# A change to a kernel

A Trainium2 kernel in raw Bass. Each change is traced through the code before it is run; then its result is given, and at the end why.

## The inputs

From the reference program:

~~~python
D_MODEL = 1024
BATCH = 1
SEQ = 256
DEPTH = 2
CHUNK = 64
N_A_LAYERS = DEPTH // 2
N_B_LAYERS = DEPTH - N_A_LAYERS
EPS = 1e-6
MA_HEADS = 8
MA_QK = 64
MA_V = D_MODEL // MA_HEADS
MA_CONV = 4
MA_QK_COLS = 2 * MA_HEADS * MA_QK
MA_PROJ = MA_QK_COLS + 2 * D_MODEL + 2 * MA_HEADS
SB_HEADS = 16
SB_DIM = D_MODEL // SB_HEADS
SB_BLOCK = 128
PEER_HEADS = 8
PEER_NKEYS = 128
PEER_EXPERTS = PEER_NKEYS * PEER_NKEYS
PEER_QDIM = 256
PEER_TOPK = 16
PEER_BLOCK = 128
N_EVEN = (DEPTH + 1) // 2
N_ODD = DEPTH // 2
DIFF_HEADS = 4
DIFF_QK_DIM = 64
DIFF_V_DIM = 2 * DIFF_QK_DIM
ATTN_Q_BLOCK = 128
MOBA_HEADS = 4
MOBA_HEAD_DIM = 128
MOBA_BLOCK = 256
MOBA_TOPK = 3
MOBA_Q_CHUNK = 64
DIFF_QK_W = DIFF_HEADS * 2 * DIFF_QK_DIM
DIFF_V_W = DIFF_HEADS * DIFF_V_DIM
MOBA_W = MOBA_HEADS * MOBA_HEAD_DIM
HY_IN_W = 2 * DIFF_QK_W + DIFF_V_W + 3 * MOBA_W
HY_MIX_W = DIFF_V_W + MOBA_W
GLA_HEADS = 4
GLA_K_W = D_MODEL // 2
GLA_V_W = D_MODEL
GLA_DK = GLA_K_W // GLA_HEADS
LN_EPS = 1e-5
def setup_inputs(seed=0):
    out = dict(first_inputs(seed))
    for name, value in second_inputs(seed + 1).items():
        if name != "x":
            out[name + "_2"] = value
    return out
def setup_inputs(seed=0):
    import zlib
    import numpy as np
    out = dict(_drawn_inputs(seed))
    spreads = {}
    factors = {'ada_b': 3.009,
     'norm_mix_g': 5.918,
     'norm_ffn_g': 4.028,
     'ma_hnorm_g': 7.322,
     'kv_ada_b': 8.0,
     'kv_norm_g': 7.892,
     'k_norm_g': 8.0,
     'sb_q_norm_g': 8.0,
     'diff_lambda_2': 2.998,
     'diff_subln_2': 30.19,
     'gla_b_gate_2': 8.0,
     'gla_norm_2': 26.594}
    for name, (base, spread) in spreads.items():
        noise = np.random.default_rng([zlib.crc32(name.encode()), seed]).standard_normal(out[name].shape)
        drawn = base * np.exp(spread * noise) if base else spread * noise
        out[name] = jnp.asarray(drawn.astype(out[name].dtype))
    for name, factor in factors.items():
        out[name] = (out[name] * factor).astype(out[name].dtype)
    return out
~~~

## The kernel

This version passes the check below. Parts that the changes do not touch are left out, as marked.

~~~python
import math
import numpy as np
import concourse.bass as bass
from concourse import mybir
from concourse.alu_op_type import AluOpType as ALU
from contextlib import ExitStack
D = 1024
T = 256
TB = T // 128
RING = 4
SPLITS = 4
EPS = 1e-6
# ... lines 13 to 23 left out
FIRST = {}
POS, ADA_POS, KINDS, BOUNDS = [], [], [], []
for _name, _pattern, _n in SEGMENTS:
    FIRST[_name] = len(POS)
    BOUNDS.append((_pattern, len(KINDS), len(KINDS) + len(_pattern) * _n))
    for _kind in _pattern * _n:
        (POS if _kind == "s" else ADA_POS).append(len(KINDS))
# ... lines 31 to 34 left out
NORMS = {"mix0": (0, 0, 1), "ffn0": (1, 3, 4), "kv": (2, 8, 9), "mix1": (3, 6, 7), "ffn1": (4, 11, 12)}
# ... lines 36 to 42 left out
STEP_AT = [j for j in range(52, 125) if (j - 52) % 8 != 7]
STEPS_BY = [sum(at <= j for at in STEP_AT) for j in range(128)]
# ... lines 45 to 50 stand in the diff
    return 16 * (pos // RING + 1)
def stride(positions, first, step, times):
    d = positions[first + step] - positions[first]
    assert d % RING == 0 and all(positions[first + step * i] == positions[first] + d * i for i in range(times))
    return d
def build(nc, io, out):
# ... lines 57 to 59 left out
    fp16 = mybir.dt.float16
# ... lines 61 to 64 left out
    with ctx:
        def sem(name):
            return ctx.enter_context(nc.semaphore(name))
        def sbuf(name, shape, dtype=fp32):
            return ctx.enter_context(nc.sbuf_tensor(name, shape, dtype))
# ... lines 70 to 76 stand in the diff
        with nc.sbuf_tensor("step_places", [128, 2, 2, 4, 128], fp16) as step_places, nc.sbuf_tensor("pick_parts", [128, 64, 2, 4, 2], fp16) as pr_parts:
            pass
        hidden = sbuf("hidden_split", [128, 3, 2, T], fp32r)
        mods = sbuf("mods", [128, ADA_ROWS, 8])
# ... lines 81 to 92 stand in the diff
        normed_low = arena[:, 0:2 * D].rearrange("p (c t) -> p c t", t=T)
        normed_tok = arena[:, 3 * D:5 * D].rearrange("p (c t) -> p c t", t=T)
        HIGH, REST = 0, 1
        class Place:
            def __init__(self, start=COMMON, end=ROUTE + 768):
                self.at, self.end = start, end
            def __call__(self, *shape, parts=128):
                n = int(np.prod(shape))
                v = arena[0:parts, self.at:self.at + n]
# ... lines 102 to 105 left out
                elif len(shape) == 3:
                    v = v.rearrange("p (a b c) -> p a b c", b=shape[1], c=shape[2])
                elif len(shape) == 4:
                    v = v.rearrange("p (a b c d) -> p a b c d", b=shape[1], c=shape[2], d=shape[3])
                return v
        class Chain:
            def __init__(self, eng, name):
                self.eng, self.sem, self.n = eng, sem(name), 0
            def __call__(self, *instructions):
# ... lines 115 to 117 left out
                self.eng.wait_ge(self.sem, self.n)
        after_dve = Chain(dve, "dve_step_done")
# ... lines 120 to 122 left out
        consts_in = sem("consts_in")
# ... lines 124 to 152 left out
        split_ready = sem("weight_split_ready")
        x_split_ready = sem("hT_split_ready")
        activated_ready = sem("activated_ready")
        product_ready = sem("product_ready")
        halves_summed = sem("wide_halves_summed")
        halves_copied = sem("second_halves_copied")
        hidden_high = sem("hidden_high_ready")
        hidden_ready = sem("hidden_ready")
# ... lines 161 to 166 stand in the diff
                mm = pe.matmul(out_, stationary(s_part), moving(m_part), start=start and n == 0, stop=stop and n == 2,
                               skip_group_check=True)
            return mm
        def wide_passes(bank, stationary, moving, start, stop):
            pe.matmul(ps[:, bank, :].rearrange("p (k t) -> p k t", k=2), stationary(HIGH), moving, start=start, stop=stop, skip_group_check=True)
            return pe.matmul(ps[:, bank, 0:T], stationary(REST), moving[:, HIGH, :], start=False, stop=stop, skip_group_check=True)
        def first_of(bank):
            return ps[:, bank, 0:T]
        def second_of(bank):
            return ps[:, bank, T:2 * T]
        def splits_until(eng, n):
            eng.wait_ge(split_ready, n)
        def high(n, i=0, step=1):
            d = stride(POS, n, step, 2) if not isinstance(i, int) else 0
            act.wait_ge(tile_full[slot(POS[n])], i * (16 * d // RING) + full(POS[n]))
            if n >= SPLITS:
                act.wait_ge(tiles_used, i * step + (n - SPLITS + 1))
            act.activation(wsplit[:, n % SPLITS, HIGH, :], ring[:, slot(POS[n]), :], ACT.Copy).then_inc(high_ready, 1)
# ... lines 185 to 187 left out
        def rest(eng, n, i=0, step=1):
            eng.wait_ge(high_ready, i * step + (n + 1))
            w = wsplit[:, n % SPLITS]
            eng.tensor_tensor(w[:, REST, :], ring[:, slot(POS[n]), :], w[:, HIGH, :].bitcast(fp32), ALU.subtract).then_inc(split_ready, 1)
# ... lines 192 to 215 left out
        def lin_rows(n0, bank, turn=None, tail=False, split=None, split0=0, between=None, bank_free=None, rows_of=lambda part, c: hTsplit[:, part, c, :]):
            def tile(c, tb, halves=(0, 1)):
                if tb in (None, 0):
                    pe.wait_ge(split_ready, n0 + c + 1)
# ... lines 220 to 235 left out
            def piece(n, tb, lo, hi):
                c = 8 - TAIL + n
                if tb == 0 and lo == 0:
                    if split is not None:
                        pe.wait_ge(split, split0 + c + 1)
                    pe.wait_ge(split_ready, n0 + c + 1)
# ... lines 242 to 253 left out
        def lin_cols(n, dst, i=0, step=1, turn=None, moving=hTsplit):
            pe.wait_ge(split_ready, i * step + (n + 1))
# ... lines 256 to 260 left out
        def first_two_cols(n, dst, second, turn):
            w, w2 = wsplit[:, n % SPLITS], wsplit[:, (n + 1) % SPLITS]
            pe.wait_ge(split_ready, n + 1)
# ... lines 264 to 273 left out
            pe.wait_ge(split_ready, n + 2)
# ... lines 275 to 277 left out
        def first_two_wide(n, bank, bank2, turn):
            w, w2 = wsplit[:, n % SPLITS], wsplit[:, (n + 1) % SPLITS]
            pe.wait_ge(split_ready, n + 1)
# ... lines 281 to 289 left out
            pe.wait_ge(split_ready, n + 2)
# ... lines 291 to 295 left out
        def gate_w_act(src):
            act.activation(gate_w(HIGH), src, ACT.Copy).then_inc(gate_w_high, 1)
        def gate_w_dve(n, src):
            dve.wait_ge(gate_w_high, n + 1)
            dve.tensor_tensor(gate_w(REST), src, gate_w(HIGH).bitcast(fp32), ALU.subtract).then_inc(gate_w_ready, 1)
# ... lines 301 to 340 left out
        def turn_act(n):
            for c0, c1 in CHUNK_GROUPS:
                act.wait_ge(turned, 4 * n + c0 // 2 + 1)
                act.activation(hTsplit[:, HIGH, c0:c1], turned_group(c0, c1), ACT.Copy).then_inc(turned_out, 1)
# ... lines 345 to 374 left out
        def rms_act(k, n0=None):
            def square(tb, at, columns):
                act.activation(tok[:, tb, columns], x[:, tb, columns], ACT.Square, accum_out=ss[:, at:at + 1]).then_inc(squares_ready, 1)
            def root(tb, squares, at, bias):
                act.wait_ge(squares_ready, squares_count(k) + squares)
                act.activation(std[:, tb:tb + 1], ss[:, at:at + 1], ACT.Sqrt, scale=1.0 / D, bias=bias).then_inc(rms_std, 1)
# ... lines 381 to 411 left out
        def residual_dve(k, gate_k, gate, done_tiles, n0, rms=None, bank=0, scale=1.0):
# ... lines 413 to 415 left out
            def added(tb, columns):
                return dve.tensor_tensor(x[:, tb, columns], x[:, tb, columns], tok[:, tb, columns], ALU.add)
# ... lines 418 to 426 left out
            added(0, high_).then_inc(x_half, 1)
            dve.wait_ge(rows_done, 3 * k + 3)
            gated(1, low)
            added(1, low).then_inc(x_third, 1)
# ... lines 431 to 435 left out
            added(1, slice(512, 768)).then_inc(x_third, 1)
            added(1, slice(768, D)).then_inc(x_ready, 1)
# ... lines 438 to 465 left out
        def ln_sum_dve(tb, columns, bank=0):
# ... lines 467 to 472 left out
        def ln_part_dve(tb, half, bank=0):
# ... lines 474 to 481 left out
        def layer_norm_dve(k, done_tiles, n0, bank=0):
# ... lines 483 to 501 left out
        def affine_steps_dve(k, turn):
# ... lines 503 to 507 left out
            def plus(tb):
                after_dve(dve.tensor_tensor(x[:, tb], x[:, tb], rows[:, 1], ALU.add))
                if tb:
                    dve.memset(stat[:, 252:253], 0.0).then_inc(x_affine, 1)
# ... lines 512 to 547 left out
        def ada_first_dve(a, acc):
            dve.wait_ge(tile_full[slot(ADA_POS[a])], full(ADA_POS[a]))
# ... lines 550 to 555 left out
        def ada_dve(a, products):
            row, c = divmod(a, 8)
            dve.wait_ge(tile_full[slot(ADA_POS[a])], full(ADA_POS[a]))
# ... lines 559 to 578 left out
        def silu_row_act(bank):
            act.wait_ge(silu_spread, 1)
            act.activation(silu_row[:], ps[:, bank:bank + 2, :].rearrange("p a b -> p (a b)"), ACT.Copy).then_inc(silu_row_ready, 1)
        def scale_dve(norm):
            k, _, scale = NORMS[norm]
            dve.wait_ge(mod_ready, scale + 1)
# ... lines 585 to 594 left out
        def gate_down0_sp():
            sp.wait_ge(ada_used, 104)
            gate_in_sp(1, edge_b)
# ... lines 598 to 600 left out
        def gate_peer1_sp():
            sp.wait_ge(pr_built, 2 * STEPS)
            gate_in_sp(3, edge_b)
# ... lines 604 to 610 left out
        def gate_act(k, bank, dst):
            act.wait_ge(gate_spread, 1)
            act.activation(dst, ps[:, bank:bank + 2, :].rearrange("p a b -> p (a b)"), ACT.Copy).then_inc(gate_ready, 1)
        PAIRS = 6
        def up_bank(j):
            return 2 + j if j < 2 else 4 + j % 3
        def up_tile(j):
# ... lines 618 to 624 stand in the diff
                if wait:
                    pe.wait_ge(activated_ready, i * PAIRS + (jbefore + j - 2))
                w = wsplit[:, (n0 + p) % SPLITS]
                for c in range(8):
                    chunk_split(turn, c)
                    if j == n - 1:
                        mm = passes(first_of(up_bank(j)), lambda part: w[:, part, c * 128:(c + 1) * 128], lambda part: hTsplit[:, part, c, :], c == 0, c == 7)
# ... lines 632 to 634 left out
            def down(j, p, i, start):
                split_wait(n0, p, i)
                pe.wait_ge(hidden_ready, i * PAIRS + (jbefore + j + 1))
                w = wsplit[:, (n0 + p) % SPLITS]
# ... lines 639 to 643 left out
            def piece(m, tb, lo, hi):
# ... lines 645 to 648 left out
                return down_part(j, wsplit[:, (n0 + p) % SPLITS], tb, lo, hi, m == TAIL - 1)
# ... lines 650 to 664 left out
        def dense_act(n0, n, jbefore, pbefore):
            def split_high(p, i):
                high(n0 + p, i, 2 * PAIRS)
            def second_half(j, i, wait):
# ... lines 669 to 671 left out
                if j == n - 1:
                    act.activation(activated[:, j % 3, :], first_of(up_bank(j)), ACT.Relu).then_inc(halves_copied, 1)
                else:
                    act.activation(activated[:, j % 3, :], second_of(up_bank(j)), ACT.Copy).then_inc(halves_copied, 1)
            def hidden_top(j, i, wait):
# ... lines 677 to 679 left out
                act.activation(hidden[:, j % 3, HIGH, :], activated[:, j % 3, :], ACT.Copy).then_inc(hidden_high, 1)
# ... lines 681 to 701 left out
        def dense_dve(n0, n, jbefore, pbefore, beside):
            def split_rest(p, i):
                rest(dve, n0 + p, i, 2 * PAIRS)
            def summed(j, i):
                dve.wait_ge(halves_copied, i * PAIRS + (halves_before + pbefore + j + 1))
                a = activated[:, j % 3, :]
                dve.tensor_tensor(a, a, first_of(up_bank(j)), ALU.add).then_inc(activated_ready, 1)
# ... lines 709 to 735 left out
            dve.wait_ge(halves_copied, halves_before + pbefore + n)
            dve.tensor_tensor(last, last, last, ALU.mult).then_inc(product_ready, 1)
            hidden_rest(n - 1, 0)
            dve.memset(stat[:, 251:252], 0.0).then_inc(activated_ready, 1)
# ... lines 740 to 879 left out
        def mlstm_act():
# ... lines 881 to 883 left out
            act.activation(ml_gate_w(HIGH), ml_gate_src(), ACT.Copy).then_inc(gate_w_high, 1)
# ... lines 885 to 888 left out
            act.activation(ml_lnf, ml_lnf, ACT.Exp, scale=-1.0).then_inc(ml_gate_act, 1)
            act.wait_ge(ml_gate_act, F_EXP)
            act.activation(ml_lnf, ml_lnf, ACT.Ln, bias=1.0).then_inc(ml_gate_act, 1)
            def tap(c):
                act.wait_ge(tiles_used, ML_T + c + 1)
                act.activation(ml_y[:, c % 2, :], ps[:, QK_BANK[c], 0:T], ACT.Copy, scale=ml_conv_w[:, c, 3:4]).then_inc(ml_tap, 1)
# ... lines 895 to 915 left out
            act.activation(ml_cols, ps[:, 6, 0:16].rearrange("p (a h) -> p a h", a=2), ACT.Copy).then_inc(ml_cols_ready, 1)
# ... lines 917 to 924 left out
            def out_high(h):
# ... lines 926 to 928 left out
                act.activation(mlstm_out(HIGH, h), ml_x[:, h % 2], ACT.Copy).then_inc(ml_xh, 1)
# ... lines 930 to 934 left out
            act.activation(ml_nm, ml_sum, ACT.Exp, scale=-1.0).then_inc(ml_gate_act, 1)
# ... lines 936 to 939 left out
            for tb in range(TB):
                act.activation(ml_v[:, tb], ps[:, 2 * tb:2 * tb + 2, :].rearrange("p a b -> p (a b)"), ACT.Copy).then_inc(ml_v_r, 1)
            highs_act(ML_T + 17, 2)
            for h in range(8):
# ... lines 944 to 949 left out
                act.activation(ml_th[:, h % 2], ps[:, 6 + h % 2, 0:T], ACT.Tanh, scale=0.5).then_inc(ml_th_r, 1)
# ... lines 951 to 965 left out
        def mlstm_dve():
            dve.wait_ge(silu_c_ready, 1)
            for a in range(16):
# ... lines 969 to 981 left out
                elif a == 9:
# ... lines 983 to 985 left out
                    dve.tensor_tensor(ml_gate_w(REST), ml_gate_src(), ml_gate_w(HIGH).bitcast(fp32), ALU.subtract).then_inc(gate_w_ready, 1)
# ... lines 987 to 1046 left out
            def out_rest(h):
                dve.wait_ge(ml_xh, h + 1)
                dve.tensor_tensor(mlstm_out(REST, h), ml_x[:, h % 2], mlstm_out(HIGH, h).bitcast(fp32), ALU.subtract).then_inc(ml_out, 1)
# ... lines 1050 to 1086 left out
            rest(dve, ML_O + 6)
            scale_dve("ffn0")
# ... lines 1089 to 1095 stand in the diff
        BLOCKS = ((0, 2, 16, 0), (2, 2, 8, 32), (4, 12, 4, 48))
        assert all(any(a0 <= a < a0 + na and b < nb for a0, na, nb, _ in BLOCKS) for a in range(16) for b in range(16) if (a + 1) * (b + 1) <= 16)
        PAIRS_KEPT = 96
        pr_cand, pr_c2 = pr(TB, 8, PAIRS_KEPT), pr(TB, PAIRS_KEPT)
        pr_g, pr_e = pr(TB, 8, 16), pr(TB, 8, 16)
        pr_pos, pr_half = pr(TB, 8, 16).bitcast(u32), pr(2, TB * 128).bitcast(u32)
        pr_halff = ps[:, 0, :].rearrange("p (n a c) -> p n a c", n=2, a=TB)
        pr_eq = pr(2, TB * 128, 16)
        pr_block, pr_mix = pr(3, TB * 128), pr(2, TB * 128)
        pr_shift, pr_mask = pr(TB * 128).bitcast(u32), pr(TB * 128).bitcast(u32)
        pr_sel = pr(2, TB, 128)
        pr_sum = pr(2, TB * 8)
        pr_iota = edge_a[:, 0:64].bitcast(fp16)
        pr_places = edge_a[:, 64:64 + 2 * T].bitcast(fp16).rearrange("p (q n a d) -> p q n a d", n=2, a=4, d=2)
# ... lines 1110 to 1116 stand in the diff
             "onehots_ready", "weighted_onehots_ready", "routing_built", "done_tiles_weighted",
             "routing_kept", "tile_weighted"))
        def step_weights(q):
            return ps[:, q % 3, :].rearrange("p (a j) -> p a j", a=STEP)
        def with_step(j):
# ... lines 1122 to 1129 stand in the diff
            if not isinstance(i, int):
                return acts_late[:, :, bass.ds(i * BODY + (j - EARLY), 1)].rearrange("p t a -> p (t a)")
            return acts_early[:, :, j] if j < EARLY else acts_late[:, :, j - EARLY]
# ... lines 1133 to 1141 stand in the diff
            def score(s):
                pe.wait_ge(pr_q_out, 16 * l + s + 1)
                if s >= 2:
                    pe.wait_ge(pr_s_out, 16 * l + s - 1)
                for tb in range(TB):
                    mm = pe.matmul(ps[:, 2 + s % 2, tb * 128:(tb + 1) * 128], pr_q[:, s % 2, tb * 128:(tb + 1) * 128],
                                   pr_sk[:, s % 2, :], start=True, stop=True)
                mm.then_inc(pr_scored, 1)
            first_two_cols(tq, ps[:, 0, 0:T], ps[:, 1, 0:T], turn)
            pe.wait_ge(pr_par, 32 * (l + 1))
# ... lines 1152 to 1156 left out
            def up(j):
                if j >= 3:
                    pe.wait_ge(activated_ready, 128 * l + j - 2)
                if j - 3 >= FIRST_STEP:
                    pe.wait_ge(pr_weighted, weighted_count(l, j - 3))
                if wide(j):
                    pe.wait_ge(split_ready, tu + j + 1)
                    w = wsplit[:, (tu + j) % SPLITS]
# ... lines 1165 to 1196 left out
            def down(j, i=0, start=False):
                pe.wait_ge(split_ready, i * BODY + (td + j + 1))
# ... lines 1199 to 1205 left out
            def piece(m, tb, lo, hi):
                j = 128 - TAIL + m
                if tb == 0 and lo == 0:
                    pe.wait_ge(split_ready, td + j + 1)
# ... lines 1210 to 1223 left out
        def peer_act(l, turn, norm, scaled):
            tq, tu, td = FIRST[f"peer{l}q"], FIRST[f"up{l}"], FIRST[f"down{l}"]
# ... lines 1226 to 1228 left out
            def scores_out(s):
# ... lines 1230 to 1232 left out
                act.activation(pr_s[:, s % 2], ps[:, 2 + s % 2, 0:T].rearrange("p (a n) -> p a n", a=2), ACT.Copy).then_inc(pr_s_out, 1)
            for s in range(16):
                act.wait_ge(tiles_used, tq + s + 1)
                if s >= 2:
                    act.wait_ge(pr_scored, 16 * l + s - 1)
                act.activation(pr_q[:, s % 2, :], ps[:, s % 2, 0:T], ACT.Copy).then_inc(pr_q_out, 1)
# ... lines 1239 to 1247 stand in the diff
                    act.activation(acts(j), acts(j), ACT.Gelu).then_inc(activated_ready, 1)
                    return
                kept, bank = STEP * STEPS_BY[j], ps[:, 4 + j % 3]
                if kept:
                    step = act.activation(bank[:, 0:kept], bank[:, 0:kept], ACT.Gelu)
# ... lines 1253 to 1259 stand in the diff
                act.activation(hidden[:, j % 3, HIGH, :], acts(j, i), ACT.Copy).then_inc(hidden_high, 1)
            def hidden_first(j):
# ... lines 1262 to 1264 left out
            def keep(q):
                act.wait_ge(pr_routed, STEPS * l + q + 1)
                act.activation(acts_late[:, STEP * q:STEP * q + STEP, STEP_AT[q] - EARLY:], step_weights(q)[:, :, STEP_AT[q]:], ACT.Copy).then_inc(pr_kept, 1)
# ... lines 1268 to 1270 left out
            for j in range(128):
# ... lines 1272 to 1280 left out
                if j == HEAD + 3:
                    act.wait_ge(pr_cols_t, l + 1)
                    for n in range(2):
                        src = ps[:, 2, T * n:T * n + T].rearrange("p (q a) -> p q a", a=STEP).unsqueeze(3).broadcast_to([128, STEPS, STEP, 2])
                        act.activation(pr_places[:, :, n], src, ACT.Copy).then_inc(pr_cols_out, 1)
# ... lines 1286 to 1299 left out
        def peer_dve(l, turn):
            tq, tu, td = FIRST[f"peer{l}q"], FIRST[f"up{l}"], FIRST[f"down{l}"]
            norm_turn_dve(turn, normed_low)
            rests_dve(tq)
            dve.wait_ge(pr_par, 32 * (l + 1))
# ... lines 1305 to 1311 left out
                both(lambda tb: dve.max_index(idx(tb)[:, 8:16], val(tb)[:, 8:16], spare(tb)))
            for s in range(16):
# ... lines 1314 to 1320 stand in the diff
                    last = dve.tensor_tensor(pr_cand[:, tb, :, at:at + na * nb].rearrange("p h (a b) -> p h a b", b=nb),
                                             v[:, :, 0, a0:a0 + na].unsqueeze(3).broadcast_to([128, 8, na, nb]),
# ... lines 1323 to 1340 left out
            first = pr_halff[:, 0].rearrange("p a c -> p (a c)")
            after_dve(dve.scalar_tensor_tensor(out=first, in0=m1, scalar=-2.0, in1=first, op0=ALU.mult, op1=ALU.add))
            after_dve(dve.scalar_tensor_tensor(out=first, in0=m2, scalar=-6.0, in1=first, op0=ALU.mult, op1=ALU.add))
            for n in range(2):
                idx = pr_idxf.rearrange("p t (h a) k -> p t h a k", a=2)[:, :, :, n, :]
# ... lines 1346 to 1351 left out
            dve.wait_ge(pr_exp, l + 1)
            after_dve(dve.tensor_reduce(pr_sum[:, 0], e, AX.X, ALU.add))
# ... lines 1354 to 1365 stand in the diff
                dve.wait_ge(activated_ready, 128 * l + STEP_AT[q])
                early, late = acts_early[:, tokens, :], acts_late[:, tokens, 0:STEP_AT[q] - EARLY]
                dve.tensor_tensor(early, early, g[:, :, 0:EARLY], ALU.mult)
                dve.tensor_tensor(late, late, g[:, :, EARLY:STEP_AT[q]], ALU.mult).then_inc(pr_routed, 1)
            def weigh_tile(j):
                n = STEP * STEPS_BY[j]
                dve.wait_ge(activated_ready, 128 * l + j + 1)
                dve.wait_ge(pr_kept, STEPS * l + STEPS_BY[j])
                place = acts(j)[:, 0:n]
                dve.tensor_tensor(place, place, ps[:, 4 + j % 3, 0:n], ALU.mult).then_inc(pr_weighted, 1)
# ... lines 1376 to 1382 stand in the diff
            def pairs(v):
                return v.unsqueeze(2).broadcast_to([128, STEP, 64, 2])
            def onehots(q):
                if q >= 2:
                    dve.wait_ge(pr_built, STEPS * l + q - 1)
                two_iotas = pr_iota.rearrange("p (j d) -> p j d", d=2).unsqueeze(1).broadcast_to([128, 2 * STEP, 64, 2])
                dve.tensor_tensor(step_places[:, q % 2].rearrange("p n a (j d) -> p (n a) j d", d=2), two_iotas,
                                  pr_places[:, q].rearrange("p n a d -> p (n a) d").unsqueeze(2).broadcast_to([128, 2 * STEP, 64, 2]),
                                  ALU.is_equal).then_inc(pr_places_r, 1)
            def weighted_onehots(q):
                dve.wait_ge(pr_places_r, STEPS * l + q + 1)
                step = dve.tensor_tensor(step_weights_in[:, q % 2].rearrange("p k a (j d) -> p k a j d", d=2),
                                         step_places[:, q % 2, 1].rearrange("p a (j d) -> p a j d", d=2).unsqueeze(1).broadcast_to([128, 2, STEP, 64, 2]),
                                         pr_parts[:, q].unsqueeze(3).broadcast_to([128, 2, STEP, 64, 2]), ALU.mult)
                step.then_inc(pr_parts_r, 1)
            def down_rest(j, i=0):
# ... lines 1399 to 1403 left out
                dve.tensor_tensor(hidden[:, j % 3, REST, :], acts(j, i), hidden[:, j % 3, HIGH, :].bitcast(fp32), ALU.subtract).then_inc(hidden_ready, 1)
                if l == 0 and j % 2 == 1 and j < 112:
                    ada_dve(48 + j // 2, edge_b)
            splits_until(dve, tu + HEAD)
            up_rest(HEAD)
            up_rest(HEAD + 1)
            for j in range(HEAD, 129):
                if j + 1 in STEP_AT:
# ... lines 1412 to 1417 stand in the diff
                    weighted_onehots(with_step(j + 1))
                if j >= 127:
# ... lines 1420 to 1426 stand in the diff
            down_rest(2)
# ... lines 1428 to 1440 left out
            residual_dve(2 * l + 1, 3 if l else 1, edge_b, td + 128, HY_T if l else SB_T, None if l else 2, scale=1.0 / PICK_SCALE)
# ... lines 1442 to 1562 left out
        def sb_act():
# ... lines 1564 to 1583 left out
            for c in range(8):
                act.wait_ge(tiles_used, SB_T + c + 1)
                square(c, c % 2)
                act.activation(sb_kT[:, c, :], ps[:, c % 2, 0:T], ACT.Copy).then_inc(sb_raw, 1)
# ... lines 1588 to 1605 left out
            for c in range(8):
                act.wait_ge(tiles_used, FIRST["sb_q"] + c + 1)
                square(8 + c, c % 2)
                act.activation(sb_qT[:, c, :], ps[:, c % 2, 0:T], ACT.Copy).then_inc(sb_q_r, 1)
# ... lines 1610 to 1620 left out
            def turned_out_(h):
# ... lines 1622 to 1624 left out
                act.activation(sb_aT[:, h % SB_TURNED], ps[:, h % 2, 0:384], ACT.Copy).then_inc(sb_t_r, 1)
            def out_high(c):
                act.wait_ge(sb_pv, 2 * c + 2)
                act.activation(hTsplit[:, HIGH, c, :], ps[:, 4 + c % 2, 0:T], ACT.Copy).then_inc(sb_oh, 1)
# ... lines 1629 to 1643 left out
            act.wait_ge(tiles_used, FIRST["sb_v"] + 8)
# ... lines 1645 to 1656 left out
        def sb_dve():
# ... lines 1658 to 1694 left out
            def out_rest(c):
                dve.wait_ge(sb_oh, c + 1)
                dve.tensor_tensor(hTsplit[:, REST, c, :], ps[:, 4 + c % 2, 0:T], hTsplit[:, HIGH, c, :].bitcast(fp32), ALU.subtract).then_inc(sb_or, 1)
            for h in range(16):
                if h == 5:
                    dve.wait_ge(tiles_used, FIRST["sb_v"] + 8)
# ... lines 1701 to 1861 left out
        def hy_act():
# ... lines 1863 to 1867 left out
            def channels(u, a):
# ... lines 1869 to 1871 left out
                act.activation(hy_x[:, u % 2, a], ps[:, channel_bank(u, a), 0:T], ACT.Copy).then_inc(hy_raw, 1)
                high(hy_tile(u) + a + 3)
            def soft(u):
                kind, h, n = UNITS[u]
                scale = 64 ** -0.5 if kind == "d" else 128 ** -0.5
# ... lines 1877 to 1885 left out
            def turned_w(u):
# ... lines 1887 to 1889 left out
                act.activation(hy_wT[:, u % 2], ps[:, 3, 0:384], ACT.Copy).then_inc(hy_t_r, 1)
# ... lines 1891 to 1899 left out
            def out_high(u, src):
                if OUT_AT[u] == 3:
                    act.wait_ge(tiles_used, HY_O)
                act.activation(mlstm_out(HIGH, OUT_AT[u]), src, ACT.Copy).then_inc(ml_xh, 1)
# ... lines 1904 to 1914 left out
            for tb in range(TB):
                act.activation(hy_v[:, tb], ps[:, 2 * tb:2 * tb + 2, :].rearrange("p a b -> p (a b)"), ACT.Copy).then_inc(hy_vr, 1)
# ... lines 1917 to 1945 left out
        def hy_dve():
# ... lines 1947 to 1957 left out
            def rotated(u):
# ... lines 1959 to 1961 left out
                first = dve.tensor_tensor(hy_t[:, 0], hy_x[:, u % 2], cos, ALU.mult)
# ... lines 1963 to 1976 left out
            def maxima(u):
                kind, h, n = UNITS[u]
                scale = 64 ** -0.5 if kind == "d" else 128 ** -0.5
                for m in range(n):
# ... lines 1981 to 1986 left out
                    dve.tensor_scalar(hy_nm[:, b, 2:4], hy_nm[:, b, 0:2], -scale, None, ALU.mult).then_inc(hy_nm_r, 1)
# ... lines 1988 to 2006 left out
            def out_rest(u, src):
                i = OUT_AT[u]
                dve.wait_ge(ml_xh, 8 + i + 1)
                dve.tensor_tensor(mlstm_out(REST, i), src, mlstm_out(HIGH, i).bitcast(fp32), ALU.subtract).then_inc(ml_out, 1)
# ... lines 2011 to 2072 left out
        def ln_pool(k, dst):
# ... lines 2074 to 2077 left out
            for r, name in enumerate(("ln_mix_g", "ln_mix_b") if k % 2 == 0 else ("ln_ffn_g", "ln_ffn_b")):
                pool.dma_start(dst[:, r, :], io[name][k // 2, :].partition_broadcast(128)).then_inc(rows_in, 16)
# ... lines 2080 to 2126 left out
        def gla_zero_pool():
            for lvl in range(GLA_LEVELS):
                for n, dst in enumerate((gl_qd, gl_kd)[:2 if lvl < GLA_LEVELS - 1 else 1]):
                    pool.wait_ge(tiles_used, FIRST["mlp0"] + 6 + 6 * lvl + 3 * n)
# ... lines 2131 to 2247 left out
        def gla_act():
            act.wait_ge(gl_low_d, 1)
            act.activation(gl_low, ps[0:16, 3, 0:T], ACT.Copy).then_inc(gl_low_r, 1)
# ... lines 2251 to 2256 left out
            def decay(lvl):
                act.wait_ge(gl_dec, lvl + 1)
                if lvl < GLA_LEVELS - 1:
                    first = gla_halves(lvl, gl_kd[:, lvl])[0]
                    act.activation(first, first, ACT.Exp, scale=1.0 / 16)
                second = gla_halves(lvl, gl_qd[:, lvl])[1]
                act.activation(second, second, ACT.Exp, scale=1.0 / 16).then_inc(gl_e, 1)
            def col_out(c):
                act.wait_ge(tiles_used, GL_C + c + 1)
                if c < 4:
                    dst, scale = gl_r[:, c], 1.0
                elif c % 2 == 0:
                    dst, scale = gl_q[:, (c - 4) // 2], 128 ** -0.5
                else:
                    dst, scale = gl_k[:, (c - 4) // 2], 1.0
                act.activation(dst, ps[:, 4 + c % 2, 0:T], ACT.Copy, scale=scale).then_inc(gl_cols, 1)
# ... lines 2273 to 2278 left out
            for tb in range(TB):
                act.activation(gl_v[:, tb], ps[:, 2 * tb:2 * tb + 2, :].rearrange("p a b -> p (a b)"), ACT.Copy).then_inc(gl_vr, 1)
# ... lines 2281 to 2290 left out
            def off(h):
# ... lines 2292 to 2294 left out
                act.activation(gl_p[:, h % 2, 1], ps[:, 4, 0:128], ACT.Copy).then_inc(gl_off, 1)
# ... lines 2296 to 2301 left out
            def out_high(h):
                act.wait_ge(ml_x_r, 12 + h + 1)
                for c in (2 * h, 2 * h + 1):
                    if c == 3:
                        act.wait_ge(tiles_used, GL_O)
                    act.activation(mlstm_out(HIGH, c), gl_r[:, c], ACT.Copy).then_inc(ml_xh, 1)
# ... lines 2308 to 2333 left out
        def gla_dve():
# ... lines 2335 to 2418 left out
            def summed(h):
                if h == 3:
                    dve.wait_ge(gl_half_masked, 1)
                if h >= 2:
                    dve.wait_ge(gl_pv, h - 1)
                dve.wait_ge(gl_masked, h + 1)
                after_dve(dve.tensor_tensor(gl_m[:, 0:1024], gl_m[:, 0:1024], gl_m[:, 1024:2048], ALU.add))
                after_dve(dve.tensor_tensor(gl_m[:, 0:512], gl_m[:, 0:512], gl_m[:, 512:1024], ALU.add))
                blocks = gl_p[:, h % 2].rearrange("p (a b) t -> p a b t", b=2)[:, :, 0, :]
                two = gl_m[:, 0:512].rearrange("p (l b t) -> p l b t", l=2, b=2)
                dve.tensor_tensor(blocks, two[:, 0], two[:, 1], ALU.add).then_inc(gl_p_r, 1)
# ... lines 2430 to 2448 left out
            def out_rest(h):
                for c in (2 * h, 2 * h + 1):
                    dve.wait_ge(ml_xh, 16 + c + 1)
                    dve.tensor_tensor(mlstm_out(REST, c), gl_r[:, c], mlstm_out(HIGH, c).bitcast(fp32), ALU.subtract).then_inc(ml_out, 1)
# ... lines 2453 to 2492 left out
        def _(eng):
            eng.dma_start(x[:], io["x"]).then_inc(x_in, 16)
            eng.dma_start(c_col, io["c"]).then_inc(c_in, 16)
            for s in range(RING):
                eng.dma_start(ring[:, s, :], io["stream"][s]).then_inc(tile_full[s], 16)
            def refill(pos, i, s_step, a_step, step):
                if KINDS[pos] == "s":
                    eng.wait_ge(split_ready, i * s_step + (POS.index(pos) + 1))
                else:
                    eng.wait_ge(ada_used, i * a_step + (ADA_POS.index(pos) + 1))
                src = io["stream"][pos + RING] if isinstance(i, int) else \
                    io["stream"][bass.ds(i * step + (pos + RING), 1), :, :].rearrange("a p n -> p (a n)")
                eng.dma_start(ring[:, slot(pos), :], src).then_inc(tile_full[slot(pos)], 16)
            beside = {"up0_late": lambda: gate_row_out_sp(1), "down0_late": gate_down0_sp, "sb": lambda: gate_row_out_sp(2), "sb_v": gate_sb_sp,
                      "up1_late": lambda: gate_row_out_sp(3), "down1_end": gate_peer1_sp}
            for (name, _, _), (pattern, lo, hi) in zip(SEGMENTS, BOUNDS):
# ... lines 2509 to 2514 left out
                with eng.Fori(0, times) as i:
# ... lines 2516 to 2520 left out
            eng.wait_ge(x_half, 5)
            eng.dma_start(by_rows[:, 0], x[:, 0]).then_inc(out_done, 16)
            for half in range(2):
                eng.wait_ge(x_ready, 8 + half)
                eng.dma_start(by_rows[:, 1, 512 * half:512 * half + 512], x[:, 1, 512 * half:512 * half + 512]).then_inc(out_done, 16)
            eng.wait_ge(out_done, 16 * 3)
        @block.gpsimd
        def _(eng):
            eng.memset(ones_col, 1.0).then_inc(ones_set, 1)
# ... lines 2530 to 2536 stand in the diff
            mlstm_pool()
# ... lines 2538 to 2540 left out
            rests_pool(FIRST["sb_out"], 3)
# ... lines 2542 to 2547 left out
            ln_pool(2, rows)
# ... lines 2549 to 2555 stand in the diff
            peer_pe(1, 4)
# ... lines 2557 to 2560 left out
        @block.scalar
        def _(eng):
# ... lines 2563 to 2569 stand in the diff
            peer_act(1, 4, "ffn1", 5)
            hy_act()
            mlp_act(0, 6)
            gla_act()
# ... lines 2574 to 2580 stand in the diff
            sb_dve()
            peer_dve(1, 4)
# ... lines 2583 to 2592 left out
def dense_tiles(up, down):
    n = up.shape[0]
    tiles = np.empty((2 * n, 128, D), up.dtype)
    tiles[0:2] = up[0:2]
    tiles[2:2 * n - 2:2] = up[2:]
# ... lines 2598 to 2636 left out
def lay_out(a):
# ... lines 2638 to 2660 left out
    io = {
# ... lines 2662 to 2679 left out
def kernel(**inputs):
# ... lines 2681 to 2684 left out
    io = {k: nc.dram_tensor("in_" + k, v.shape, mybir.dt.float32, kind="ExternalInput").ap() for k, v in arrays.items()}
# ... lines 2686 to 2689 left out
~~~

## The check

Each version is built for the chip and then run in the instruction-level simulator with its race detector on. The run must end, and the outputs must be finite and agree with the reference within bounds. A version can fail by a data race, a semaphore race, a deadlock, NaN or inf, wrong values, a read of memory that it has not written, or a refusal by the build. The simulator fills memory that was never written with NaN and refuses most reads of bytes that still belong to an earlier tile.

## Change 1, to the kernel above

~~~diff
--- before.py
+++ after.py
@@ -45,6 +45,7 @@
 FIRST_STEP = STEP_AT[0]
 EARLY = 51
 EXP_AT = 14
+WIDE = [j for j in range(128) if 30 <= j < 51 or 52 <= j < 96]
 def slot(pos):
     return pos % RING
 def full(pos):
@@ -70,7 +71,6 @@
         ring = sbuf("weight_ring", [128, RING, D])
         x = sbuf("x", [128, TB, D])
         ident = sbuf("ident", [128, 128])
-        iota = sbuf("iota", [128, 128])
         stat = sbuf("stat", [128, 256])
         wsplit = sbuf("weight_split", [128, SPLITS, 2, D], fp32r)
         hTsplit = sbuf("hT_split", [128, 2, 8, T], fp32r)
@@ -81,12 +81,12 @@
         gains = sbuf("gains", [128, len(NORMS), 8])
         silu_row = sbuf("silu_c_row", [128, D])
         ln_cols = sbuf("ln_columns", [128, 2 * len(LN_TURNS), 8])
-        ROUTE, EDGE = T * 128, T * 128 + 768 + D
+        ROUTE, EDGE = T * 128, T * 128 + 768 + D + 64
         with nc.sbuf_tensor("below_q_input", [128, ROUTE - 16 * T], fp32), nc.sbuf_tensor("q_input_split", [128, 2, 8, T], fp32r) as q_input:
             pass
         arena = sbuf("arena", [128, EDGE])
         ps = ctx.enter_context(nc.psum_tensor("ps", [128, 8, 512], fp32))
-        edge_a, edge_b = arena[:, ROUTE:ROUTE + 768], arena[:, ROUTE + 768:EDGE]
+        edge_a, edge_b = arena[:, ROUTE:ROUTE + 768], arena[:, ROUTE + 768:ROUTE + 768 + D]
         rows = arena[:, 0:3 * D].rearrange("p (r n) -> p r n", r=3)
         tok = arena[:, 3 * D:5 * D].rearrange("p (a n) -> p a n", a=TB)
         COMMON = 5 * D
@@ -161,6 +161,8 @@
         gate_w_high = sem("gate_weight_high")
         gate_w_ready = sem("gate_weight_split")
         out_done = sem("out_done")
+        negated = sem("weight_negated")
+        added_in = sem("weight_added_in")
         def passes(out_, stationary, moving, start, stop):
             order = ((HIGH, HIGH), (HIGH, REST), (REST, HIGH))
             for n, (s_part, m_part) in enumerate(order):
@@ -618,7 +620,7 @@
             return j if j < 2 else 2 * j - 2
         def split_wait(n0, p, i):
             pe.wait_ge(split_ready, i * (2 * PAIRS) + (n0 + p + 1))
-        halves_before = 42
+        halves_before = 2 * len(WIDE)
         def dense_pe(n0, n, jbefore, turn_n):
             def up(j, p, i, wait, turn=None):
                 split_wait(n0, p, i)
@@ -1089,7 +1091,7 @@
             rest(dve, ML_O + 7)
             residual_dve(0, 0, ml_gate, ML_O + 8, FIRST["peer0q"], 1, bank=4)
         pr = Place(start=EARLY * T, end=ROUTE)
-        pr_sk, pr_iota16 = pr(2, 128), pr(16)
+        pr_sk, pr_iota32 = pr(2, 128), pr(128)
         pr_q, pr_s, pr_s2 = pr(2, T), pr(2, TB, 128), pr(TB, 128)
         pr_val, pr_idxf = pr(TB, 16, 16), pr(TB, 16, 16)
         pr_idx = pr(TB, 16, 16).bitcast(u32)
@@ -1110,7 +1112,8 @@
         STEP = 4
         STEPS = T // STEP
         assert len(STEP_AT) == STEPS and EARLY < FIRST_STEP
-        step_weights_in = edge_b.bitcast(fp16).rearrange("p (r k a j) -> p r k a j", r=2, k=2, a=STEP)
+        second_halves = arena[:, ROUTE + 64 + 2 * T:ROUTE + 64 + 3 * T]
+        step_weights_in = arena[:, ROUTE + 64 + 3 * T:EDGE].bitcast(fp16).rearrange("p (r k a j) -> p r k a j", r=2, k=2, a=STEP)
         (pr_par, pr_q_out, pr_scored, pr_s_out, pr_topped, pr_chosen, pr_exp_in, pr_exp, pr_cols_t, pr_cols_out,
          pr_places_r, pr_parts_r, pr_built, pr_routed, pr_kept, pr_weighted) = (sem("peer_" + s) for s in (
              "params_in", "q_out", "scored", "scores_out", "topped", "chosen", "exp_in_ready", "exp_ready", "cols_turned", "cols_out",
@@ -1122,8 +1125,12 @@
             return STEP_AT.index(j) if j in STEP_AT else None
         def weighted_count(l, j):
             return (128 - FIRST_STEP) * l + j - FIRST_STEP + 1
+        def added(j):
+            return FIRST_STEP + 4 <= j < 125 and j % 4 == 0
+        def added_count(l, j):
+            return sum(added(m) for m in range(128)) * l + sum(added(m) for m in range(j + 1))
         def wide(j):
-            return 30 <= j < 51
+            return j in WIDE
         def wide_count(l, j):
             return sum(wide(m) for m in range(128)) * l + sum(wide(m) for m in range(j + 1))
         def acts(j, i=0):
@@ -1133,9 +1140,16 @@
         def peer_pool(l):
             pool.wait_ge(src_ready, src_done(4 if l else 1))
             pool.dma_start(pr_sk, io["sub_keys"][l]).then_inc(pr_par, 16)
-            pool.dma_start(pr_iota16, io["iota"][:, 0:16]).then_inc(pr_par, 16)
+            pool.dma_start(pr_iota32, io["iota"]).then_inc(pr_par, 16)
             rests_pool(FIRST[f"peer{l}q"] + 3, 13)
             rests_pool(FIRST[f"up{l}"], HEAD)
+            for j in range(128):
+                if added(j):
+                    n, k = FIRST[f"up{l}"] + j, added_count(l, j)
+                    pool.wait_ge(negated, k)
+                    if k > 1:
+                        pool.wait_ge(added_in, 16 * (k - 1))
+                    pool.dma_start(wsplit[:, n % SPLITS, REST, :], ring[:, slot(POS[n]), :], accum_op=ALU.add).then_inc(added_in, 16)
         def peer_pe(l, turn):
             tq, tu, td = FIRST[f"peer{l}q"], FIRST[f"up{l}"], FIRST[f"down{l}"]
             turn_pe(turn)
@@ -1239,9 +1253,20 @@
                 high(tq + s + 3)
                 if s:
                     scores_out(s - 1)
+            def next_high(j):
+                if not added(j + 3):
+                    high(tu + j + 3)
+                if added(j + 4):
+                    n = tu + j + 4
+                    high(n)
+                    act.activation(wsplit[:, n % SPLITS, REST, :], ring[:, slot(POS[n]), :], ACT.Copy, scale=-1.0).then_inc(negated, 1)
             def activate(j):
                 act.wait_ge(tiles_used, tu + j + 1)
-                if wide(j):
+                if wide(j) and j >= FIRST_STEP:
+                    act.activation(second_halves, second_of(4 + j % 3), ACT.Copy).then_inc(halves_copied, 1)
+                    next_high(j)
+                    act.wait_ge(halves_summed, wide_count(l, j))
+                elif wide(j):
                     act.activation(acts(j), second_of(4 + j % 3), ACT.Copy).then_inc(halves_copied, 1)
                     high(tu + j + 3)
                     act.wait_ge(halves_summed, wide_count(l, j))
@@ -1253,7 +1278,8 @@
                 if kept < T:
                     step = act.activation(acts(j)[:, kept:T], bank[:, kept:T], ACT.Gelu)
                 step.then_inc(activated_ready, 1)
-                high(tu + j + 3)
+                if not (wide(j) and j >= FIRST_STEP):
+                    next_high(j)
             def hidden_top(j, i=0):
                 if not (isinstance(i, int) and j < 3):
                     act.wait_ge(tiles_used, i * BODY + (td + j - 2))
@@ -1314,7 +1340,7 @@
                 dve.wait_ge(pr_s_out, 16 * l + s + 1)
                 top16(lambda tb: pr_s[:, s % 2, tb], lambda tb: pr_s2[:, tb], lambda tb: pr_val[:, tb, s], lambda tb: pr_idx[:, tb, s])
                 dve.memset(stat[:, 253:254], 0.0).then_inc(pr_topped, 1)
-            after_dve(dve.tensor_copy(pr_idxf, pr_idx))
+            after_dve(dve.tensor_copy(pr_iota, pr_iota32), dve.tensor_copy(pr_idxf, pr_idx))
             for tb in range(TB):
                 v = pr_val[:, tb].rearrange("p (h a) k -> p h a k", a=2)
                 for a0, na, nb, at in BLOCKS:
@@ -1354,12 +1380,21 @@
             after_dve(dve.reciprocal(pr_sum[:, 1], pr_sum[:, 0]))
             dve.tensor_tensor(g, e, pr_sum[:, 1].unsqueeze(2).broadcast_to([128, 16, 16]), ALU.mult).then_inc(pr_chosen, 1)
             def up_rest(j):
+                if added(j):
+                    return
+                if added(j - 1):
+                    dve.wait_ge(added_in, 16 * added_count(l, j - 1))
+                    dve.memset(stat[:, 252:253], 0.0).then_inc(split_ready, 1)
                 rest(dve, tu + j)
                 if HEAD <= j < HEAD + 16 and (j - HEAD) % 2:
                     ada_dve((104 if l else 40) + (j - HEAD) // 2, edge_b)
             def summed(j):
                 dve.wait_ge(halves_copied, wide_count(l, j))
-                dve.tensor_tensor(acts(j), acts(j), first_of(4 + j % 3), ALU.add).then_inc(halves_summed, 1)
+                first = first_of(4 + j % 3)
+                if j >= FIRST_STEP:
+                    dve.tensor_tensor(first, second_halves, first, ALU.add).then_inc(halves_summed, 1)
+                else:
+                    dve.tensor_tensor(acts(j), acts(j), first, ALU.add).then_inc(halves_summed, 1)
             def weigh(q):
                 g, tokens = step_weights(q), slice(STEP * q, STEP * q + STEP)
                 dve.wait_ge(pr_built, STEPS * l + q + 1)
@@ -1376,7 +1411,6 @@
             def weight_parts():
                 dve.wait_ge(pr_cols_t, l + 1)
                 whole = ps[:, 3, 0:T].rearrange("p (q a) -> p q a", a=STEP).unsqueeze(3).broadcast_to([128, STEPS, STEP, 2])
-                dve.tensor_copy(pr_iota, iota[:])
                 after_dve(dve.tensor_scalar(pr_parts[:, :, 0], whole, PICK_SCALE, None, ALU.mult))
                 after_dve(dve.scalar_tensor_tensor(out=pr_parts[:, :, 1], in0=whole, scalar=PICK_SCALE, in1=pr_parts[:, :, 0], op0=ALU.mult, op1=ALU.subtract))
                 dve.wait_ge(pr_cols_out, 2 * (l + 1))
@@ -1412,6 +1446,8 @@
                     if with_step(j + 1) == 0:
                         weight_parts()
                     onehots(with_step(j + 1))
+                if j - 1 >= FIRST_STEP and wide(j - 1):
+                    summed(j - 1)
                 if j - 1 in STEP_AT:
                     weigh(with_step(j - 1))
                 if j + 1 in STEP_AT:
@@ -1420,7 +1456,7 @@
                     down_rest(j - 127)
                 if j + 2 < 131:
                     up_rest(j + 2)
-                if j < 128 and wide(j):
+                if j < FIRST_STEP and wide(j):
                     summed(j)
                 if j - 1 >= FIRST_STEP:
                     weigh_tile(j - 1)
@@ -2530,7 +2566,6 @@
             eng.memset(rms_eps, EPS).then_inc(ones_set, 1)
             eng.memset(ln_eps, LN_EPS).then_inc(ones_set, 1)
             eng.dma_start(ident[:], io["ident"]).then_inc(consts_in, 16)
-            eng.dma_start(iota[:], io["iota"]).then_inc(consts_in, 16)
             eng.dma_start(mods[:], io["mods"]).then_inc(mods_in, 16)
             eng.dma_start(gains[:], io["gains"]).then_inc(mods_in, 16)
             eng.dma_start(ln_cols[:], io["ln_columns"]).then_inc(mods_in, 16)
@@ -2549,7 +2584,7 @@
             ln_pool(3, rows)
         @block.tensor
         def _(eng):
-            eng.wait_ge(consts_in, 32)
+            eng.wait_ge(consts_in, 16)
             mlstm_pe()
             peer_pe(0, 1)
             sb_pe()
@@ -2563,7 +2598,7 @@
             eng.wait_ge(c_in, 16)
             eng.activation(silu_c, c_col, ACT.Silu).then_inc(silu_c_ready, 1)
             eng.wait_ge(x_in, 16)
-            eng.wait_ge(consts_in, 32)
+            eng.wait_ge(consts_in, 16)
             mlstm_act()
             peer_act(0, 1, "ffn0", 2)
             sb_act()
@@ -2574,7 +2609,7 @@
             mlp_act(1, 8)
         @block.vector
         def _(eng):
-            eng.wait_ge(consts_in, 32)
+            eng.wait_ge(consts_in, 16)
             eng.wait_ge(x_in, 16)
             mlstm_dve()
             peer_dve(0, 1)
~~~

### Trace

1. Hunks in order.
   - `WIDE` adds 52..95 to 30..50.
   - `iota` (512 B per partition) goes, and `EDGE` grows by 64 fp32 words (256 B). `edge_b` keeps its 1024 words.
   - Semaphores `negated` and `added_in` are new. `halves_before` becomes `2 * len(WIDE)`.
   - `pr_iota16` becomes `pr_iota32`, with 128 words.
   - `second_halves` is new and `step_weights_in` moves up 64 words.
   - `added(j)`, `added_count` and the Pool accumulate DMA loop appear, and `wide` becomes `j in WIDE`.
   - `next_high` and a late wide branch enter `activate`.
   - `pr_iota` is written earlier. `up_rest` skips added tiles, and `summed` moves for late tiles.
   - The `iota` load goes and the `consts_in` waits drop to 16.

2. Space. Is the arena still legal? SBUF shrinks by 512 B and grows by 256 B, so the total falls. In words from ROUTE: `pr_iota` is 0..64, `pr_places` 64..576, `second_halves` 576..832, `step_weights_in` 832..1856. The last holds 2*2*4*128 = 2048 fp16 = 1024 words, and EDGE-ROUTE is 768+1024+64 = 1856. It fits exactly. The `pr` region holds 77*256 = 19712 words. The visible requests, `pr_sk` to `pr_sum`, come to about 16.7K with the 112 extra words. There is room.

3. Aliases. `second_halves` covers the tail of `edge_a` and 64 words of `edge_b`. Its first write is `activate(52)`. `ada_dve(..., edge_b)` runs in `up_rest` for `HEAD <= j < HEAD + 16`. HEAD's value is left out. The ACT write at 52 follows PE tile 52, which follows `rest(52)`, so ada work at lower j is ordered before it on DVE. The later ada use of `edge_b` is in `down_rest`. The `gate_peer1_sp` load waits for `pr_built` 2*STEPS. The last step is at 124, and `up(124)` waits for `pr_weighted` of tile 121, so `summed(95)` is long past. Closed for the printed users.

4. Names. `iota` and `pr_iota16` vanish. The printed uses of `iota` are both replaced. No printed line reads `pr_iota16` except the load. Lines 1323 to 1340 and 1346 to 1351 are left out, so a surviving use there cannot be decided. `pr_iota32` is loaded with the second `pr_par` increment, DVE waits for `32 * (l + 1)`, and the copy to fp16 stands in `after_dve` before any one-hot. The integers 0..127 are exact in fp16.

5. Which tiles are added? `56 <= j < 125`, multiples of 4: 56, 60, ..., 124, or 18 per layer. The highs must keep their order, since `rest` counts `high_ready`. At j=52 `next_high` issues high 55, then 56 and the negation. At 53, `added(56)` suppresses it. At 54 it issues 57, at 55 58, at 56 59 and 60. The order is unbroken. At 120 it issues 123 and 124; at 121 none; at 122 125. At 127 it issues 130, as before.

6. Is the split slot free at the early high? For n = tu+56, `high` waits for `tiles_used` >= tu+53, which is what `activate(52)` has just waited for. Slot n%4 is therefore free of tile 52 for both HIGH and REST. The ring tile needs tile 52's slot released by `split_ready` tu+53, given by DVE at j=50. For 60 the release is `split_ready` tu+57, from the memset in `up_rest(57)` at DVE j=55. PE tile 56 needs that count too, and `activate(56)` follows PE. No cycle.

7. Value in REST. The ACT line reads `ring`, not HIGH, with scale -1.0. Does adding `ring` give zero? The output is fp32r, so the stored value is the rounded -w. That rounding is symmetric, and it equals -HIGH. The accumulate then gives w - HIGH, which is what `rest` computes. The Trainium skill's DMA page says accumulate and cast during DMA are both for the GpSimd queue, and that a float32r destination always casts; the issuing engine is legal. If w were rounded before the add, REST would be zero for 18 tiles. The page does not state where the rounding falls. This stays a risk.

8. Accumulate ordering. Pool waits for `negated` k, incremented by the ACT instruction that wrote REST. ACT had itself waited for `tile_full`. `added_in` 16*(k-1) serializes the DMAs, so one semaphore never counts two in flight. Layer 1 continues: k starts at 19 and waits for 288. DVE waits for `16 * added_count(l, j - 1)`, the full count, before its memset raises `split_ready`. Both the PE read of REST and the SP refill of the ring wait on that count. The DMA page's warning that an accumulate reads its destination and writes it later is met: nobody touches REST in between.

9. `split_ready` order. DVE at j=54 runs `up_rest(56)`, which returns. At j=55 `up_rest(57)` increments for 56, then rest 57. Counts match indices: tu+57, then tu+58. At j=123 `up_rest(125)` covers 124. Every added tile is followed by a nonadded one.

10. Late wide exchange, j=52. ACT copies the second half to `second_halves`, increments `halves_copied`, runs `next_high(52)` and waits for `halves_summed` = 22. DVE iteration 53 runs `onehots`, then `summed(52)`, which waits for `halves_copied` 22 (21 early ones plus this). ACT then applies Gelu to the bank, in place for the `kept` columns and into `acts(j)` for the rest. Before `summed(52)`, DVE iteration 52 needed high 54, given in `activate(51)`, and runs no `weigh_tile`. Middle, j=75: `summed(75)` in iteration 76 precedes `weigh_tile(75)`. Last, j=95: iteration 96, with `halves_copied` 65. Layer 1 adds 65, and dense then starts from 130, matching `halves_before`.

11. PSUM. Do ACT and DVE meet on bank 4+j%3? DVE touches it after the copy completes and ACT returns after `halves_summed`, with only SBUF work between. `up(j)` for the same bank waits for `activated_ready` of j-3 and `pr_weighted`. `summed` has one SBUF input, one PSUM input and a 4-byte PSUM output, so it is legal. The single `second_halves` buffer is rewritten only after `halves_summed`. No collision.

12. `weigh` now comes after `summed(j-1)`. If ACT's `keep(q)` stood before `activate(j-1)`, ACT would wait for `pr_routed` while DVE waited for `halves_copied`: a deadlock. The call of `keep` is in lines 1272 to 1280, left out. The PE wide branch for stepped tiles is also partly in 1165 to 1196, so where the step builds sit is undecided. Printed lines show no cycle.

13. `consts_in`: one DMA remains and the three printed waits ask for 16, so the full count is met. Pool now stays in `peer_pool` until tile 124, and its later loads serve later phases on the printed order.

14. Weighing. No printed line gives a failure. The riskiest access is the accumulating DMA into REST, ordered by `negated` before it and by `dve.wait_ge(added_in, ...)` after it. What remains is the fp32r cast, the left-out placement of `keep` and the builds, and a possible left-out use of `pr_iota16`. The forecast is a pass, with moderate confidence.

Verdict before the run: it passes the check (chance of passing: 68 in 100).

### Result

The version passed the check.

## Why change 1 passed

A near version failed with a data race:

~~~text
PsumBankConflict: PSUM bank conflict (core 0): DVE READ(ps) and the earlier PE WRITE(ps) both use PSUM bank 2, partitions 0-31, and nothing orders them: the earlier instruction is PE instruction #12409 and engine DVE is only synchronized with PE instructions through #12384.
Prior Instruction I-15991 :  PE Matmult out=[dt.float32@ps_set+1024:[[4096, 128], [1, 256]]] in=[dt.float32r@hT_split_set+1280:[[4096, 128], [1, 256]], dt.float32r@weight_split_set+1664:[[8192, 128], [1, 128]]] start_tensor_calc=False stop_tensor_calc=False tile_size=(128, 128) tile_position=(0, 0) 
[cut]
~~~

From that version to this one:

~~~diff
--- before.py
+++ after.py
@@ -46,4 +46,5 @@
 EARLY = 51
 EXP_AT = 14
+WIDE = [j for j in range(128) if 30 <= j < 51 or 52 <= j < 96]
 def slot(pos):
     return pos % RING
@@ -620,5 +621,5 @@
         def split_wait(n0, p, i):
             pe.wait_ge(split_ready, i * (2 * PAIRS) + (n0 + p + 1))
-        halves_before = 42
+        halves_before = 2 * len(WIDE)
         def dense_pe(n0, n, jbefore, turn_n):
             def up(j, p, i, wait, turn=None):
@@ -1130,5 +1131,5 @@
             return sum(added(m) for m in range(128)) * l + sum(added(m) for m in range(j + 1))
         def wide(j):
-            return 30 <= j < 51 or 52 <= j < 96
+            return j in WIDE
         def wide_count(l, j):
             return sum(wide(m) for m in range(128)) * l + sum(wide(m) for m in range(j + 1))
~~~

The easiest place to break was a running count used far from the edit. `WIDE` holds 21 + 44 = 65 tiles, and both peer layers increment `halves_copied` once per wide tile. The semaphore therefore stands at 130 when the dense layers begin. `halves_before = 2 * len(WIDE)` gives 130, so in `summed(0, 0)` the wait `halves_before + pbefore + j + 1` can be met only by new ACT copies. Each of those copies reads the bank that PE filled for that tile; the wait that orders it behind PE is not among the printed lines (669 to 671 are left out).

The near version had the same tiles, `30 <= j < 51 or 52 <= j < 96`, but kept `halves_before = 42`, the count for 2 × 21 tiles. Its base was 88 too low, so increments left from the peer layers could meet the early dense waits. DVE would then read `first_of(up_bank(j))` while PE was still writing.

The message fits. The PE write at `ps_set+1024`, 256 wide, is the first half of bank 2 (1024 / 512), and `up_bank(0)` is 2. DVE was synchronized only through PE #12384, against #12409. The DVE instruction is not printed, so `summed(0, 0)` is the likely reader. The deciding rule, that two engines' accesses to one PSUM bank must be ordered, is in the message and on the Trainium skill's PSUM page. The stale base comes from the code.

The trace in hindsight. The forecast was right. Step 10 decided it: it counted 65 per layer and matched the dense start of 130 to `halves_before`, though step 14 named the accumulating DMA as the riskiest access instead. The pass settles, for the simulator, the left-out doubts of steps 4, 12 and 13: a surviving `pr_iota16`, the place of `keep` and the later Pool work. It also shows that the casting accumulate of step 7 gives values within the bound. It does not show where the rounding falls, nor what a chip does (not run). Steps 3, 4, 12 and 14 leaned on left-out lines such as HEAD's value and lines 1272 to 1280.

To carry over. When a change makes more iterations increment a shared semaphore, recount every later wait whose base is a literal total. A base that is too low lets old increments satisfy the wait and removes its ordering.
